# A change to a kernel

A Trainium2 kernel in raw Bass. Each change is traced through the code before it is run; then its result is given, and at the end why.

## The inputs

From the reference program:

~~~python
D_MODEL = 1024
BATCH = 1
SEQ = 256
DEPTH = 2
N_META = 16
EXPAND = 2
D_INNER = EXPAND * D_MODEL
BLOCK = 128
ROPE_THETA = 10000.0
EPS = 1e-6
NEG_INF = -1e30
MLA_HEADS = 8
MLA_Q_RANK = 384
MLA_KV_RANK = 256
MLA_NOPE = 128
MLA_ROPE = 64
MLA_QK = MLA_NOPE + MLA_ROPE
MLA_V = 128
MLA_WIDTH = MLA_HEADS * MLA_V
SWA_HEADS = 8
SWA_KV_HEADS = 2
SWA_REP = SWA_HEADS // SWA_KV_HEADS
SWA_HEAD_DIM = 128
SWA_WINDOW = 128
SWA_WIDTH = SWA_HEADS * SWA_HEAD_DIM
SWA_KV_WIDTH = SWA_KV_HEADS * SWA_HEAD_DIM
LRU_WIDTH = D_INNER
LRU_BLOCKS = 16
LRU_BLOCK_DIM = LRU_WIDTH // LRU_BLOCKS
LRU_C = 8.0
CONV_WIDTH = 4
CONV_PAD_LEFT = 2
CONV_PAD_RIGHT = 1
EVEN_SPLITS = (MLA_Q_RANK, MLA_KV_RANK, MLA_ROPE, SWA_WIDTH, SWA_KV_WIDTH, SWA_KV_WIDTH, D_INNER)
EVEN_IN = MLA_Q_RANK + MLA_KV_RANK + MLA_ROPE + SWA_WIDTH + 2 * SWA_KV_WIDTH + D_INNER
ODD_SPLITS = (LRU_WIDTH, D_INNER)
ODD_IN = LRU_WIDTH + D_INNER
N_EVEN = (DEPTH + 1) // 2
N_ODD = DEPTH // 2
CHUNK = 64
def setup_inputs(seed=0):
    out = dict(first_inputs(seed))
    for name, value in second_inputs(seed + 1).items():
        if name != "x":
            out[name + "_2"] = value
    return out
def setup_inputs(seed=0):
    import zlib
    import numpy as np
    out = dict(_drawn_inputs(seed))
    spreads = {}
    factors = {'norm_g': 7.154,
     'mla_g_q_lat': 8.0,
     'mla_g_kv_lat': 8.0,
     'mla_g_qn': 8.0,
     'mla_g_kn': 8.0,
     'swa_g_qn': 8.0,
     'swa_g_kn': 8.0,
     'swa_sink': 8.0,
     'lru_b_a': 64.0,
     'lru_b_x': 62.419,
     'lb_logits_2': 200.0,
     'hgrn_norm_2': 200.0,
     'lru_conv_b': 8.0,
     'ffn1_norm_2': 8.0,
     'ffn1_w_gate_2': 7.73,
     'ffn1_w_up_2': 7.203,
     'ffn1_w_down_2': 7.214,
     'mix_norm_2': 36.601,
     'pool_w_2': 5.001,
     'pool_scale_2': 51.553,
     'w_pool_proj_2': 4.983,
     'ffn2_norm_2': 8.0,
     'ffn2_w_gate_2': 7.696,
     'ffn2_w_up_2': 7.245,
     'ffn2_w_down_2': 7.247,
     'w_hgrn_proj_2': 3.05}
    for name, (base, spread) in spreads.items():
        noise = np.random.default_rng([zlib.crc32(name.encode()), seed]).standard_normal(out[name].shape)
        drawn = base * np.exp(spread * noise) if base else spread * noise
        out[name] = jnp.asarray(drawn.astype(out[name].dtype))
    for name, factor in factors.items():
        out[name] = (out[name] * factor).astype(out[name].dtype)
    return out
~~~

## The kernel

This version passes the check below. Parts that the changes do not touch are left out, as marked.

~~~python
from contextlib import ExitStack, contextmanager
import numpy as np
import concourse.bass as bass
from concourse import mybir
F32 = mybir.dt.float32
F32R = mybir.dt.float32r
U32 = mybir.dt.uint32
ALU = mybir.AluOpType
ACT = mybir.ActivationFunctionType
AX_X = mybir.AxisListType.X
P = 128
D = 1024
# ... lines 13 to 15 left out
T1 = N_META + SEQ
T2 = SEQ
EPS = 1e-6
# ... lines 19 to 96 left out
def odd_place(kind, n, q=0):
# ... lines 98 to 102 left out
NH = 8
# ... lines 104 to 118 left out
class Count:
    def __init__(self, eng, sem):
        self.eng, self.sem, self.base, self.k = eng, sem, 0, 0
    def up(self, ins):
        ins.then_inc(self.sem, 1)
        self.k += 1
    def wait(self):
        self.eng.wait_ge(self.sem, self.base + self.k)
    def step(self, ins):
        self.up(ins)
        self.wait()
# ... lines 130 to 138 left out
def program(nc, stream, x0, cols, rope, mats, band, levels, inv_count, out):
    slabs = stream.shape[0]
    ncols = cols.shape[1]
    with ExitStack() as ctx:
        def sb(name, shape, dt=F32):
            return ctx.enter_context(nc.sbuf_tensor(name, shape, dt))
        def sem(name):
            return ctx.enter_context(nc.semaphore(name))
        PS = ctx.enter_context(nc.psum_tensor("PS", [P, 8, 512], F32))
# ... lines 148 to 161 left out
        ones = sb("ones", [P, P])
        warm = sb("warm", [P, 2])
        lb = sb("lb", [P, 12, LAYERS, HEADS])
        sp = sb("sp", [P, 4, 32])
        rms = sb("rms", [P, 8])
        qscale = sb("qscale", [P, 2 * NH, 3])
# ... lines 168 to 173 left out
        work = sb("work", [P, 22464])
        taken = [0]
        def part(*dims):
            n = int(np.prod(dims))
            ap = work[:, taken[0]:taken[0] + n]
            taken[0] += n
            assert taken[0] <= work.shape[1], taken[0]
            if len(dims) == 2:
                return ap.rearrange("p (a b) -> p a b", a=dims[0])
            if len(dims) == 3:
                return ap.rearrange("p (a b c) -> p a b c", a=dims[0], b=dims[1])
            return ap
        QN, QR, KN, KR = part(NH, T1), part(4, T1), part(NH, T1), part(NH, T1)
        halves = part(2)
        QS, KS, G = part(NH, T1), part(2, T1), part(16, T1)
        PE_, SQPE, PER = part(T1), part(T1), part(T1)
        VM, VS = part(3, 1024), part(3, 256)
# ... lines 191 to 197 stand in the diff
        UR = zf[:, 6:8, :]
        ROT = [G[:, 12:14, :], G[:, 14:16, :]]
        zflat = zf[:, :, :].rearrange("p c t -> p (c t)")
        SB = [zflat[:, b * 3 * (T1 + 1):(b + 1) * 3 * (T1 + 1)].rearrange("p (a k) -> p a k", a=3) for b in range(2)]
        PT = [XG[:, :, :, :].rearrange("p a b t -> p (a b) t")[:, 0:3, :], TAB[:, 0:3, :]]
        maskR, identR = [hH[:, 0, :], hH[:, 1, :], hL[:, 0, :]], hL[:, 1, 0:P]
        MASK = work[:, at_xg + 3 * T1:at_xg + 6 * T1].rearrange("p (a t) -> p a t", a=3)
        taken[0] = 0
        XC = part(2, 4, T1)
        LA, LW, LI = part(2, 8, T1), part(2, 8, T1), part(2, 8, T1)
        GR, GS = part(2, 4, T2), part(4, T2)
        WL = part(WHOLE, SLAB)
        HS = zf[:, 0:2, :]
        taken[0] = 0
        lv = part(8, P)
        inv = part(4, T2)
        fz, Ee, Lg, Mx, Kt, Qt, Pf, Sf = (part(HD) for _ in range(8))
        Aa = part(2 * HEADS, P)
        Ab = Sf[:, 0:HEADS * P].rearrange("p (h s) -> p h s", s=P)
        V = Mx[:, :].rearrange("p (t n) -> p t n", t=2)
        og = part(HD)
        gt = part(16, T2)
        u, wa, wb = (part(4, POOL_PAD + T2) for _ in range(3))
        rsb, rsc = part(T2), part(2)
        nH, nL = YH[:, DC:2 * DC, :], YL[:, DC:2 * DC, :]
        dH, dL = YH[:, 0:4, 0:T2], YL[:, 0:4, 0:T2]
        pH, pL = YH[:, 4:8, 0:T2], YL[:, 4:8, 0:T2]
        M = fz
        landed = [sem(f"landed{i}") for i in range(RAW)]
        hi_ready, lo_ready, w_used = sem("hi_ready"), sem("lo_ready"), sem("w_used")
        x_loaded = [sem(f"x_loaded{j}") for j in range(4)]
        cols_loaded, ident_loaded, c_loaded, x_ready = sem("cols_loaded"), sem("ident_loaded"), sem("c_loaded"), sem("x_ready")
        consts, warm_ready, zeroed = sem("consts"), sem("warm_ready"), sem("zeroed")
        pair_ready = sem("pair_ready")
        sq_ready, ssq_ready, root_ready = sem("sq_ready"), sem("ssq_ready"), sem("root_ready")
        zf_ready, zhi_ready, zlo_ready = sem("zf_ready"), sem("zhi_ready"), sem("zlo_ready")
        sg_ready = sem("sg_ready")
        hf_ready, hhi_ready, hlo_ready = sem("hf_ready"), sem("hhi_ready"), sem("hlo_ready")
        dve_step, act_step, pool_step = sem("dve_step"), sem("act_step"), sem("pool_step")
        lb_d, lb_a = sem("lb_d"), sem("lb_a")
        tile_out, v_out = sem("tile_out"), sem("v_out")
        c2_loaded, u2_clear = sem("c2_loaded"), sem("u2_clear")
        job_out, m_loaded = sem("job_out"), sem("m_loaded")
        csq_ready, css_done, croot_ready = sem("csq_ready"), sem("css_done"), sem("croot_ready")
# ... lines 242 to 247 stand in the diff
        sp_d, sp_a = sem("sp_d"), sem("sp_a")
        whole_landed, out_used = [sem(f"whole_landed{i}") for i in range(WHOLE)], sem("out_used")
        tap_done, xc_ready, lru_done, lru_out = sem("tap_done"), sem("xc_ready"), sem("lru_done"), sem("lru_out")
        gs_ready, gp_ready, li_ready, la_ready, tau_ready, sw_ready = sem("gs_ready"), sem("gp_ready"), sem("li_ready"), sem("la_ready"), sem("tau_ready"), sem("sw_ready")
        oy_ready = sem("oy_ready")
        fsig_ready, logsig_ready, mixf_ready = sem("fsig_ready"), sem("logsig_ready"), sem("mixf_ready")
        ksig_ready, ps_ready, ex_ready = sem("ksig_ready"), sem("ps_ready"), sem("ex_ready")
        m_ready, lv_done, a_ready = sem("m_ready"), sem("lv_done"), sem("a_ready")
        d_ready, dhi_ready, dlo_ready = sem("d_ready"), sem("dhi_ready"), sem("dlo_ready")
        phi_ready, plo_ready = sem("phi_ready"), sem("plo_ready")
        o_done, osq_ready, oss_done, odiag_ready, ospread_done, oms_ready, oroot_ready = sem("o_done"), sem("osq_ready"), sem("oss_done"), sem("odiag_ready"), sem("ospread_done"), sem("oms_ready"), sem("oroot_ready")
        hg_ready, ghi_ready, glo_ready = sem("hg_ready"), sem("ghi_ready"), sem("glo_ready")
        mf_ready, mhi_ready, mlo_ready = sem("mf_ready"), sem("mhi_ready"), sem("mlo_ready")
        sums_ready = sem("sums_ready")
        xhi_done, xlo_done, xsq_ready, xss_ready = sem("xhi_done"), sem("xlo_done"), sem("xsq_ready"), sem("xss_ready")
        xss_done, xroot_ready, rsb_ready = sem("xss_done"), sem("xroot_ready"), sem("rsb_ready")
        ga_ready, up_ready, f_out = sem("ga_ready"), sem("up_ready"), sem("f_out")
# ... lines 265 to 283 left out
        def odd(k):
            return Slab(0, 0).at(E_SLABS + k)
        def highs(s):
            return s.n + 1
        RING_SOURCE, WHOLE_SOURCE = odd_source()
        def ring(kind, n):
            return odd(RING_ORDER.index((kind, n)))
        def odd_bank(kind, n, q=0):
            return odd_place(kind, n, q)[0]
        J_KS, J_K, J_Q, J_V, J_VS, J_END = 6, 12, 24, 36, 42, 45
        J_QS = (8, 9, 10, 11, 20, 21, 22, 23)
        EVEN_SOURCE = even_source()
        UNITS = [("pe", 0), ("sk", 0), ("sq", 0), ("sq", 1), ("mk", 0), ("mk", 1), ("sq", 2), ("mk", 2), ("sq", 3)]
        UNITS += [("mq", 0), ("mk", 3), ("mq", 1), ("mq", 2), ("mq", 3)]
        UNIT_AT = (7, 9, 11, 13, 14, 16, 17, 18, 19, 21, 22, 23, 24, 25)
        KEYS = ("sk", "mk")
        def y_slot(n):
# ... lines 301 to 308 stand in the diff
            for j in range(4):
                sp.dma_start(X[:, 2 * j:2 * j + 2, :], x0[:, 2 * j:2 * j + 2, :]).then_inc(x_loaded[j], 16)
            sp.dma_start(raw[:, 0, :], stream[0]).then_inc(landed[0], 16)
            sp.dma_start(C[:], cols).then_inc(cols_loaded, 16)
            for s in range(1, RAW):
# ... lines 314 to 321 stand in the diff
            def load(n):
                sp.wait_ge(lo_ready, n - RAW + 1)
                if n < E_SLABS:
                    source = EVEN_SOURCE[n]
                elif n < E_SLABS + O_RING:
                    source = E_SLABS + RING_SOURCE[n - E_SLABS]
                else:
                    source = n + WHOLE_SLABS + (n >= second)
                sp.dma_start(raw[:, n % RAW, :], stream[source]).then_inc(landed[n % RAW], 16)
            def turns(a, b, behind):
                with sp.Fori(a, b) as turn:
                    for s in range(RAW):
                        sp.wait_ge(lo_ready, turn * RAW + s - RAW + 1)
                        sp.dma_start(raw[:, s, :], stream[turn * RAW + s + behind]).then_inc(landed[s], 16)
            for n in range(RAW, first * RAW):
                load(n)
            turns(first, second // RAW, WHOLE_SLABS)
# ... lines 339 to 343 left out
            for c in range(DC):
                sp.wait_ge(out_ready, c + 1)
                sp.dma_start(out[:, c, :], zf[:, c, 0:T2]).then_inc(stored, 16)
            sp.wait_ge(stored, 16 * DC)
        @block.gpsimd
        def _(pool):
            step = Count(pool, pool_step)
            pool.memset(ones[:], 1.0).then_inc(consts, 1)
            pool.memset(warm[:], 1.0).then_inc(warm_ready, 1)
            pool.memset(stat[:], 0.0).then_inc(consts, 1)
            pool.memset(qscale[:], 1.0).then_inc(consts, 1)
            pool.memset(halves, 0.0).then_inc(zeroed, 1)
            pool.memset(KR, 0.0).then_inc(zeroed, 1)
            pool.wait_ge(zeroed, 2)
            for a in range(2):
                pool.memset(halves[64 * a:64 * a + 64, a:a + 1], 1.0).then_inc(zeroed, 1)
            pool.memset(SQPE[64:128], 0.0).then_inc(zeroed, 1)
            pool.wait_ge(zeroed, 5)
            pool.memset(fixed[:, 0:1], EPS).then_inc(consts, 1)
            pool.wait_ge(uout_ready, len(UNITS))
# ... lines 364 to 376 left out
            step.up(pool.memset(wa[:], 0.0))
# ... lines 378 to 382 left out
            for lay in range(LAYERS):
# ... lines 384 to 388 left out
                for g in range(4):
                    w = (wa, wb)[g % 2]
                    step.up(pool.tensor_tensor(w[:, g, B0:], w[:, g, B0:], inv[:, g, :], ALU.mult))
                step.wait()
# ... lines 393 to 404 left out
        def _(act):
# ... lines 406 to 473 left out
            def mixer(lay, e):
# ... lines 475 to 483 left out
                def later(k, slab=True):
# ... lines 485 to 489 left out
                    elif k < M_OG:
                        last = act.activation(u[:, k - M_U, POOL_PAD:], at, ACT.Copy)
                    elif k < M_G:
# ... lines 493 to 516 left out
                for h in range(4):
                    step.up(act.activation(heads(Pf, h), heads(Lg, h), ACT.Abs, bias=lb[:, 10, lay, h:h + 1]))
                step.wait()
# ... lines 520 to 542 left out
                for j, m in enumerate(LEVELS):
# ... lines 544 to 581 left out
            def unit_squares(i):
                kind, j = UNITS[i]
                b, pair = i % 2, slice(2 * j, 2 * j + 2)
                act.wait_ge(job_out, {"pe": 6, "sk": J_KS + 2, "sq": J_QS[2 * j + 1] + 1, "mk": J_K + 2 * j + 2, "mq": J_Q + 2 * j + 6}[kind])
                if i >= 2:
                    act.wait_ge(uss_done, i - 1)
                turned = [k for k in range(i % 2, i, 2) if UNITS[k][0] != "mk"]
                if kind != "mk" and turned:
                    act.wait_ge(uout_ready, turned[-1] + 1)
                if kind == "pe":
                    act.activation(SQPE[0:64], PE_[0:64], ACT.Square)
                    last = act.activation(XG[:, b, 0, :], PE_[:], ACT.Copy, scale=C[:, C_KR:C_KR + 1])
                elif kind == "mk":
                    last = act.activation(usq[b][:, 0:2, :], KN[:, pair, :], ACT.Square)
                elif kind == "mq":
                    act.activation(usq[b][:, 0:2, :], QN[:, pair, :], ACT.Square)
                    act.activation(usq[b][:, 2, :], QR[:, j, :], ACT.Square)
                    last = act.activation(XG[:, b, 0, :], QR[:, j, :], ACT.Copy, scale=C[:, C_QR:C_QR + 1])
                else:
                    src, g = (KS[:, 0:2, :], C_SK) if kind == "sk" else (QS[:, pair, :], C_SQ)
# ... lines 602 to 607 stand in the diff
                    act.wait_ge(ums_ready, k + 1)
                    act.activation(UR, RT[:], ACT.Sqrt).then_inc(uroot_ready, 1)
            def even_layer():
                for i in range(5):
                    job(even(i), [(i, cf[:, i, :], P, T1)])
                act.wait_ge(job_out, 5)
                for c in range(5):
                    act.activation(csq[:, c, :], cf[:, c, :], ACT.Square).then_inc(csq_ready, 1)
                job(even(E_PE), [(5, PE_[:], P, T1)])
                act.wait_ge(css_done, 2)
                act.activation(RT[:, 0, :], PS[:, 0, 0:T1], ACT.Sqrt, bias=eps_col, scale=1.0 / 384)
                act.activation(RT[:, 1, :], PS[:, 1, 0:T1], ACT.Sqrt, bias=eps_col, scale=1.0 / 256).then_inc(croot_ready, 1)
                def units_at(p):
                    if p + 1 in UNIT_AT:
                        unit_squares(UNIT_AT.index(p + 1))
                    if p in UNIT_AT:
                        unit_root(UNIT_AT.index(p))
# ... lines 625 to 640 left out
                for i, q in enumerate(Q_ORDER):
                    job(even(E_Q + i), [(J_Q + 2 * i + a, QN[:, 2 * q + a, :] if q < 4 else QR[:, 2 * q + a - 8, :], P, T1) for a in range(2)])
                    units_at(E_Q + i)
                for i in range(2):
                    job(even(E_V + i), [(J_V + 3 * i + t, VM[0:m, t, 512 * i:512 * i + 512], m, 512) for t, (_, m) in enumerate(ROWS)])
                    units_at(E_V + i)
                split(even(E_VS + LEAD))
                act.wait_ge(qms_ready, 1)
                act.activation(qscale[:], qscale[:], ACT.Sqrt).then_inc(qroot_ready, 1)
                job(even(E_VS + 1), [(J_VS + t, VS[0:m, t, :], m, 256) for t, (_, m) in enumerate(ROWS)])
                act.preload_act_table_set("exp_and_others")
                def exps(n):
# ... lines 653 to 655 left out
                    for t, (_, m) in enumerate(ROWS):
                        act.wait_ge(nb_ready, 3 * n + t + 1)
                        act.activation(SB[b][0:m, t, 0:T1], PS[0:m, t, 0:T1], ACT.Exp, bias=stat[0:m, b, 1, t:t + 1],
                                       scale=qscale[0:m, n, t:t + 1], accum_out=stat[0:m, b, 2, t:t + 1]).then_inc(e_done, 1)
# ... lines 660 to 689 left out
                for k in range(16):
# ... lines 691 to 693 left out
                    if k == 1:
                        act.wait_ge(sp_d, 1)
                        act.activation(sp[:, 1], sp[:, 0], ACT.Exp, scale=-1.0).then_inc(sp_a, 1)
# ... lines 697 to 702 left out
            def odd_layer():
# ... lines 704 to 732 left out
                def decay(g, r):
                    k = 4 * g + r
                    act.wait_ge(lru_out, 4 * k + 4)
                    for d in range(2):
                        n = 16 * d + k
                        last = act.activation(LA[:, g % 2, 2 * r + d, :], LW[:, g % 2, 2 * r + d, :], ACT.Exp, scale=sp[:, 1, n:n + 1],
                                              bias=sp[:, 1, n:n + 1])
                    last.then_inc(la_ready, 1)
                def tau(g, r):
                    k = 4 * g + r
                    act.wait_ge(la_ready, k + 1)
                    for d in range(2):
                        n = 16 * d + k
                        lw = LW[:, g % 2, 2 * r + d, :]
                        last = act.activation(lw, lw, ACT.Tanh, scale=sp[:, 3, n:n + 1], bias=sp[:, 3, n:n + 1])
# ... lines 748 to 809 left out
        def _(dve):
# ... lines 811 to 840 left out
            def residual(n, s, scale, j):
                if j < 3:
                    dve.wait_ge(sums_ready, 3 * n + j + 1)
                elif s is None:
# ... lines 845 to 911 left out
            def mixer(lay, e, col):
# ... lines 913 to 941 left out
                for h in range(4):
                    step.up(dve.tensor_scalar(heads(Mx, h), heads(Lg, h), lb[:, 8, lay, h:h + 1], lb[:, 7, lay, h:h + 1],
                                              ALU.add, ALU.max))
                split(base.at(7 + LEAD))
                for h in range(4):
                    step.up(dve.scalar_tensor_tensor(heads(Sf, h), heads(Lg, h), lb[:, 8, lay, h:h + 1], heads(fz, h),
                                                     ALU.add, ALU.subtract))
                split(base.at(8 + LEAD))
                step.wait()
# ... lines 951 to 964 left out
                for j, m in enumerate(LEVELS):
# ... lines 966 to 971 left out
                    mask = lv[:, j:j + 1, :].to_broadcast([P, 8, P])
# ... lines 973 to 977 left out
                    if j < 7:
                        dve.wait_ge(ps_ready, lay * 8 + j + 1)
                        sl, _ = tree(Sf, m)
                        pl, pr = tree(Pf, m)
                        B = HD // (2 * m)
                        step.step(dve.tensor_tensor(sl, sl, pr[:, :, m - 1:m].to_broadcast([P, B, m]), ALU.add))
                        dve.tensor_tensor(pr, pr, pl[:, :, m - 1:m].to_broadcast([P, B, m]), ALU.add).then_inc(ps_ready, 1)
# ... lines 985 to 992 left out
                step.up(dve.scalar_tensor_tensor(og[:], Ee[:], 1.0, og[:], ALU.add, ALU.mult))
# ... lines 994 to 1000 left out
                step.wait()
                dve.wait_ge(osq_ready, lay + 1)
                step.up(dve.tensor_tensor(og[:], og[:], PS[:, 2:4, :].rearrange("p b t -> p (b t)"), ALU.mult))
                dve.wait_ge(oss_done, lay + 1)
                dve.tensor_scalar(rms[:], PS[:, 0, 0:8], 4.0 / P, 4.0 * EPS, ALU.mult, ALU.add).then_inc(oms_ready, 1)
# ... lines 1006 to 1008 left out
                dve.tensor_tensor(Lg[:, :].rearrange("p (n t) -> p n t", t=P), ident[:, None, :].to_broadcast([P, 8, P]),
                                  rms[:, :, None].to_broadcast([P, 8, P]), ALU.mult).then_inc(odiag_ready, 1)
# ... lines 1011 to 1032 left out
            def first_parts():
                dve.scalar_tensor_tensor(sp[:, 0], lam, -1.0, lam, ALU.mult, ALU.max).then_inc(sp_d, 1)
                step.up(dve.tensor_scalar(C[:, C_BA:C_BA + 64], C[:, C_BA:C_BA + 64], 0.5, None, ALU.mult))
                LB = C[:, C2 + LAYERS * C_LAYER + DC:C2 + LAYERS * C_LAYER + DC + 8].rearrange("p (l h) -> p l h", l=LAYERS)
                step.step(dve.tensor_tensor(lb[:, 11, 0], LB[:, 0], LB[:, 1], ALU.max))
                step.up(dve.tensor_tensor(lb[:, 0, 0], LB[:, 0], lb[:, 11, 0], ALU.subtract))
                dve.tensor_tensor(lb[:, 0, 1], LB[:, 1], lb[:, 11, 0], ALU.subtract).then_inc(lb_d, 1)
            def middle_parts():
                dve.wait_ge(sp_a, 1)
                step.step(dve.tensor_scalar(sp[:, 2], sp[:, 1], 2.0, None, ALU.add))
                step.step(dve.reciprocal(sp[:, 2], sp[:, 2]))
                step.step(dve.tensor_tensor(sp[:, 1], sp[:, 1], sp[:, 2], ALU.mult))
                step.step(dve.tensor_tensor(sp[:, 2], sp[:, 1], sp[:, 1], ALU.mult))
                step.step(dve.tensor_scalar(sp[:, 3], sp[:, 2], 1.0 / 17, None, ALU.mult))
                for odd_n in (15, 13, 11, 9, 7, 5, 3):
                    step.step(dve.scalar_tensor_tensor(sp[:, 3], sp[:, 3], 1.0 / odd_n, sp[:, 2], ALU.add, ALU.mult))
                step.step(dve.scalar_tensor_tensor(sp[:, 3], sp[:, 3], 1.0, sp[:, 1], ALU.add, ALU.mult))
                step.step(dve.tensor_scalar(sp[:, 3], sp[:, 3], 4.0, None, ALU.mult))
                step.step(dve.tensor_scalar(sp[:, 2], lam, -2.0, 0.0, ALU.mult, ALU.max))
                step.step(dve.tensor_tensor(sp[:, 3], sp[:, 3], sp[:, 2], ALU.add))
                step.up(dve.tensor_scalar(sp[:, 1], sp[:, 3], -2.0, None, ALU.mult))
# ... lines 1054 to 1056 left out
                step.up(dve.tensor_tensor(lb[:, 3, 0], lb[:, 1, 0], lb[:, 2, 1], ALU.mult))
                step.step(dve.tensor_tensor(lb[:, 3, 1], lb[:, 1, 1], lb[:, 2, 1], ALU.mult))
                step.step(dve.tensor_tensor(lb[:, 2, 0], lb[:, 3, 0], lb[:, 3, 1], ALU.add))
                step.up(dve.tensor_tensor(lb[:, 4, 0], lb[:, 3, 0], lb[:, 3, 0], ALU.subtract))
                step.step(dve.tensor_tensor(lb[:, 4, 1], lb[:, 2, 0], lb[:, 3, 0], ALU.subtract))
                step.step(dve.tensor_scalar(lb[:, 9], lb[:, 4], -1.0, 1.0, ALU.mult, ALU.add))
                step.up(dve.tensor_scalar(lb[:, 5], lb[:, 4], 1e-18, None, ALU.max))
                dve.tensor_scalar(lb[:, 6], lb[:, 9], 1e-18, None, ALU.max).then_inc(lb_d, 1)
                step.up(dve.tensor_scalar(lb[:, 2], lb[:, 4], 0.0, NEVER, ALU.is_le, ALU.mult))
                step.step(dve.tensor_scalar(lb[:, 3], lb[:, 9], 0.0, NEVER, ALU.is_le, ALU.mult))
            def last_parts():
                dve.wait_ge(lb_a, 3)
                step.up(dve.tensor_tensor(lb[:, 7], lb[:, 7], lb[:, 2], ALU.add))
                step.step(dve.tensor_tensor(lb[:, 8], lb[:, 8], lb[:, 3], ALU.add))
                step.step(dve.tensor_tensor(lb[:, 10], lb[:, 8], lb[:, 7], ALU.subtract))
            def even_layer():
                def c_scale():
                    dve.wait_ge(croot_ready, 1)
                    step.step(dve.reciprocal(RT[:], RT[:]))
                    for c in range(5):
                        dve.scalar_tensor_tensor(cf[:, c, :], cf[:, c, :], C[:, C_CN + c:C_CN + c + 1], RT[:, c // 3, :],
                                                 ALU.mult, ALU.mult).then_inc(cf_ready, 1)
                def unit(i):
# ... lines 1080 to 1104 stand in the diff
                def finish(i, inverted=False):
                    kind, j = UNITS[i]
                    b, pair = i % 2, slice(2 * j, 2 * j + 2)
                    if kind in KEYS and not inverted:
                        invert(i, 0)
                        invert(i, 1)
                    if kind == "mk":
                        step.wait()
                        dve.scalar_tensor_tensor(KN[:, pair, :], KN[:, pair, :], gain[:], UR, ALU.mult, ALU.mult)
                        dve.tensor_tensor(KR[0:64, 2 * j, :], PER[0:64, :], UR[0:64, 0, :], ALU.mult)
# ... lines 1115 to 1121 stand in the diff
                            last = dve.tensor_tensor(QS[:, pair, :], ROT[b], XG[:, b], ALU.add)
                        else:
                            step.step(dve.tensor_tensor(ROT[b], ROT[b], XG[:, b], ALU.add))
                            last = dve.tensor_tensor(KS[:], ROT[b], UR, ALU.mult)
                    last.then_inc(uout_ready, 1)
                def finish_at(p):
                    if p - 1 in UNIT_AT:
                        finish(UNIT_AT.index(p - 1))
                for i in range(E_KS):
                    split(even(i + LEAD))
# ... lines 1132 to 1138 stand in the diff
                    if i and p - 1 in UNIT_AT and UNITS[i - 1][0] == "mk":
                        invert(i - 1, 0)
                        unit(i)
                        invert(i - 1, 1)
                        finish(i - 1, True)
                        split(even(p + LEAD))
                    else:
                        finish_at(p)
                        split(even(p + LEAD))
                        if i is not None:
                            unit(i)
                    if p == E_KS + 2:
                        for c in range(5):
                            dve.wait_ge(chi_ready, c + 1)
                            dve.tensor_tensor(cL[:, c, :], cf[:, c, :], f32(cH[:, c, :]), ALU.subtract).then_inc(clo_ready, 1)
                finish_at(E_VS)
                split(even(E_VS + LEAD))
                dve.wait_ge(uout_ready, len(UNITS))
                step.up(dve.tensor_scalar(qscale[:, 0:NH], qscale[:, 0:NH], 1.0 / 192, EPS, ALU.mult, ALU.add))
                dve.tensor_scalar(qscale[:, NH:], qscale[:, NH:], 1.0 / 128, EPS, ALU.mult, ALU.add).then_inc(qms_ready, 1)
                split(even(E_VS + 1 + LEAD))
                dve.wait_ge(qroot_ready, 1)
                step.step(dve.reciprocal(qscale[:], qscale[:]))
                step.up(dve.tensor_scalar(nsink[:], C[:, C_SINK:C_SINK + NH], -1.0, None, ALU.mult))
                step.up(dve.tensor_scalar(qscale[:, 0:NH], qscale[:, 0:NH], QK_SCALE[0], None, ALU.mult))
                step.step(dve.tensor_scalar(qscale[:, NH:], qscale[:, NH:], QK_SCALE[1], None, ALU.mult))
                step.step(dve.tensor_scalar(nq[:], qscale[:, NH:], -1.0, None, ALU.mult))
                def shift(n):
                    b, kind, h = n % 2, n // NH, n % NH
                    for t, (_, m) in enumerate(ROWS):
# ... lines 1169 to 1174 left out
                        else:
                            last = dve.scalar_tensor_tensor(stat[0:m, b, 1, t:t + 1], top, -1.0, qscale[0:m, n, t:t + 1], ALU.mult, ALU.mult)
                        last.then_inc(nb_ready, 1)
                def normalize(n):
# ... lines 1179 to 1183 left out
                    step.up(dve.reciprocal(stat[0:96, b, 0, 0:2], stat[0:96, b, 2, 0:2]))
                    step.step(dve.reciprocal(stat[0:80, b, 0, 2:3], stat[0:80, b, 2, 2:3]))
                    for t, (_, m) in enumerate(ROWS):
# ... lines 1187 to 1224 left out
            def odd_layer():
                def conv(g, r, slab=True):
# ... lines 1227 to 1231 left out
                    for k, to, at in ((0, xc[:, 2:], u[:, 0:T1 - 2]), (1, xc[:, 1:], u[:, 0:T1 - 1]), (3, xc[:, 0:T1 - 1], u[:, 1:])):
                        w = C_CW + 16 * k + n
                        last = dve.scalar_tensor_tensor(to, at, C[:, w:w + 1], to, ALU.mult, ALU.add)
# ... lines 1235 to 1245 left out
                def driven(g, r):
# ... lines 1247 to 1249 left out
                    dve.scalar_tensor_tensor(li, li, 1.0, XC[:, g % 2, r:r + 1, :].to_broadcast([P, 2, T1]),
                                             ALU.add, ALU.mult).then_inc(li_ready, 1)
                def weighed(g, r):
# ... lines 1253 to 1256 left out
                    step.up(dve.tensor_tensor(li, li, lw, ALU.mult))
                def scans(g, r):
                    n, gb = 4 * g + r, g % 2
                    step.wait()
                    step.up(dve.tensor_tensor_scan(HS[:, 0, :], LA[:, gb, 2 * r, :], LI[:, gb, 2 * r, :], 0.0, ALU.mult, ALU.add))
# ... lines 1262 to 1308 left out
            dve.tensor_tensor(Lg[:, 0:T2].rearrange("p (n t) -> p n t", t=P), ident[:, None, :].to_broadcast([P, 2, P]),
                              rsc[:, :, None].to_broadcast([P, 2, P]), ALU.mult).then_inc(odiag_ready, 1)
# ... lines 1311 to 1316 left out
        def _(pe):
            def mm3(to, s, k, xh, xl, start, stop):
                wh, wl = w_hi[:, s.slot, k * P:(k + 1) * P], w_lo[:, s.slot, k * P:(k + 1) * P]
                pe.matmul(to, wh, xh, start=start, stop=False, skip_group_check=True)
                pe.matmul(to, wh, xl, start=False, stop=False, skip_group_check=True)
                return pe.matmul(to, wl, xh, start=False, stop=stop, skip_group_check=True)
            def norm(v, T):
# ... lines 1324 to 1326 left out
                for j in range(4):
                    pe.wait_ge(pair_ready, 4 * v + j + 1)
                    last = pe.matmul(PS[:, 6, 0:T], ones[:], zf[:, 2 * j, 0:T], start=j == 0, stop=j == 3)
                last.then_inc(ssq_ready, 1)
                fill(12 if v == 0 else 8)
            def fill(n):
                for _ in range(n):
                    pe.matmul(PS[:, 7, 0:T2], ones[:], ones[:, None, :].to_broadcast([P, 2, P]), start=True, stop=True, skip_group_check=True)
            def beside(slabs, banks, v):
                pe.wait_ge(lo_ready, slabs[-1].n + 1)
                pe.wait_ge(root_ready, v + 1)
                for k in range(DC):
                    pe.wait_ge(zlo_ready, v * DC + k + 1)
                    for s, to in zip(slabs, banks):
                        last = mm3(to, s, k, zH[:, k, :], zL[:, k, :], k == 0, k == DC - 1)
                        if k == DC - 1:
                            last.then_inc(w_used, 1)
            def from_z(s, to, T=T2, xo=0):
                pe.wait_ge(lo_ready, s.n + 1)
                for k in range(DC):
                    last = mm3(to, s, k, zH[:, k, xo:xo + T], zL[:, k, xo:xo + T], k == 0, k == DC - 1)
# ... lines 1348 to 1358 left out
            def half(b):
# ... lines 1360 to 1362 left out
                    pe.wait_ge(job_out, j - 3)
                return PS[0:rows, 4 + j % 4, 0:width]
            def rows3(to, x, k, m0, m, s, at, width, start, stop):
                xh, xl = x[0][:, k, m0:m0 + m], x[1][:, k, m0:m0 + m]
                wh, wl = w_hi[:, s.slot, at:at + width], w_lo[:, s.slot, at:at + width]
                pe.matmul(to, xh, wh, start=start, stop=False, skip_group_check=True)
                pe.matmul(to, xh, wl, start=False, stop=False, skip_group_check=True)
                return pe.matmul(to, xl, wh, start=False, stop=stop, skip_group_check=True)
            def even_layer():
                beside([even(i) for i in range(FIRST)], [job(i) for i in range(FIRST)], 0)
                for i in range(FIRST, 6):
                    from_z(even(i), job(i), T1)
                for c in range(5):
                    pe.wait_ge(csq_ready, c + 1)
                    last = pe.matmul(PS[:, c // 3, 0:T1], ones[:], csq[:, c, :], start=(c in (0, 3)), stop=(c in (2, 4)))
                    if c in (2, 4):
                        last.then_inc(css_done, 1)
# ... lines 1380 to 1407 stand in the diff
                        unit(UNIT_AT.index(p))
# ... lines 1409 to 1415 stand in the diff
                    from_z(even(e_qs(i)), job(J_QS[i]), T1)
                    units_at(e_qs(i))
                for i in range(4):
                    swa_query(i)
                pe.wait_ge(clo_ready, 5)
                for i in range(2):
                    s = even(E_K + i)
                    pe.wait_ge(lo_ready, s.n + 1)
                    for a in range(4):
                        to = job(J_K + 4 * i + a)
                        for k in range(2):
                            last = mm3(to, s, 2 * a + k, cH[:, 3 + k, :], cL[:, 3 + k, :], k == 0, k == 1)
                    last.then_inc(w_used, 1)
                    units_at(E_K + i)
                for i in range(4, 8):
                    swa_query(i)
                for i in range(6):
                    s = even(E_Q + i)
                    pe.wait_ge(lo_ready, s.n + 1)
                    for a in range(2):
                        to = job(J_Q + 2 * i + a)
                        for k in range(3):
                            last = mm3(to, s, 3 * a + k, cH[:, k, :], cL[:, k, :], k == 0, k == 2)
                    last.then_inc(w_used, 1)
                    units_at(E_Q + i)
                for i in range(2):
                    s = even(E_V + i)
                    pe.wait_ge(lo_ready, s.n + 1)
                    for t, (m0, m) in enumerate(ROWS):
                        to = job(J_V + 3 * i + t, m, 512)
                        for k in range(2):
                            last = rows3(to, (cH, cL), 3 + k, m0, m, s, k * 512, 512, k == 0, k == 1)
                    last.then_inc(w_used, 1)
                    units_at(E_V + i)
                for i in range(2):
                    s = even(E_VS + i)
                    pe.wait_ge(lo_ready, s.n + 1)
                    for t, (m0, m) in enumerate(ROWS):
                        to = job(J_VS + t, m, 256)
                        for c in range(4):
                            last = rows3(to, (zH, zL), 4 * i + c, m0, m, s, c * 256, 256, i == 0 and c == 0, i == 1 and c == 3)
                    last.then_inc(w_used, 1)
                pe.wait_ge(uout_ready, len(UNITS))
                pe.wait_ge(job_out, J_END)
                def scores(n):
# ... lines 1461 to 1463 left out
                    for t, (m0, m) in enumerate(ROWS):
                        if n:
                            pe.wait_ge(e_done, 3 * (n - 1) + t + 1)
                        to = PS[0:m, t, 0:T1]
                        if kind == 0:
                            pe.matmul(to, QN[:, h, m0:m0 + m], KN[:, h, :], start=True, stop=False)
                            last = pe.matmul(to, QR[:, h // 2, m0:m0 + m], KR[:, h, :], start=False, stop=True)
                        else:
                            pe.matmul(to, QS[:, h, m0:m0 + m], KS[:, h // 4, :], start=True, stop=False)
                            last = pe.matmul(to, identR[:, 0:m], maskR[t], start=False, stop=True)
                        last.then_inc(s_done, 1)
                def turned(n):
# ... lines 1476 to 1479 left out
                    for kt, (k0, km) in enumerate(ROWS):
                        for t, (m0, m) in enumerate(ROWS):
                            last = pe.transpose(PS[0:km, 3 + kt, m0:m0 + m], SB[b][0:m, t, k0:k0 + km], ident[0:m, 0:m])
                    last.then_inc(t_done, 1)
                def values(n):
# ... lines 1485 to 1488 left out
                    for kt, (k0, km) in enumerate(ROWS):
# ... lines 1490 to 1499 left out
                for k in range(16):
# ... lines 1501 to 1503 left out
                    for m in (0, 1, 2, 3, 4, 5, 7, 6) if k == 0 else range(DC):
                        if k == 0:
                            if m == 0:
                                pe.wait_ge(e_done, 3 * 2 * NH)
                            elif m == 3:
                                values(2 * NH - 1)
                            elif m == 7:
                                pe.wait_ge(gate_ready, 2 * NH)
                            elif m == 6:
# ... lines 1513 to 1517 left out
            def odd_layer():
                def tile(kind, n, q=0, width=T1):
                    bank, older = odd_place(kind, n, q)
                    if older:
# ... lines 1522 to 1524 left out
                        elif was == "gate":
# ... lines 1526 to 1565 left out
            def enter(base, e, banks, columns=False):
# ... lines 1567 to 1575 left out
                if columns:
                    for t in range(2):
                        pe.matmul(PS[:, 1, t:t + 1], zf[:, 0, t * P:(t + 1) * P], ones[:, 0:1], start=True, stop=True)
                pe.matmul(PS[:, 0, 0:T2], ones[:], zf[:, 0, 0:T2], start=True, stop=True).then_inc(xss_done, 1)
# ... lines 1580 to 1585 left out
            def ffn(base, f0, e):
# ... lines 1587 to 1592 left out
                down(base.at(ffn_d(0)), *half(0), True, False)
                with pe.Fori(0, FF // 2 - 1) as i:
                    for b in range(2):
# ... lines 1596 to 1600 left out
                        down(g.at(2), *half(1 - b), False, False)
                pe.wait_ge(hlo_ready, f0 + FF)
                down(base.at(FFN_SLABS - 1), *half(1), False, True)
            def mixer(lay, e):
                base = layer_slab(lay, K_MIX)
                def project(k, j, first=False):
# ... lines 1607 to 1609 left out
                    elif j >= 4:
# ... lines 1611 to 1644 left out
                for j, m in enumerate(LEVELS):
# ... lines 1646 to 1668 left out
                for h in range(HEADS):
                    to = PS[:, 2 + h // 2, (h % 2) * T2:(h % 2 + 1) * T2]
                    vh = V[:, :, h * P:(h + 1) * P]
                    pe.matmul(to[:, 0:P], vh[:, 0, :], Aa[:, 2 * h, :], start=True, stop=True, skip_group_check=True)
                    pe.matmul(to[:, P:2 * P], vh[:, 0, :], Ab[:, h, :], start=True, stop=False, skip_group_check=True)
                    last = pe.matmul(to[:, P:2 * P], vh[:, 1, :], Aa[:, 2 * h + 1, :], start=False, stop=True, skip_group_check=True)
# ... lines 1675 to 1677 left out
                for n in range(8):
                    last = pe.matmul(PS[:, 0, n:n + 1], Lg[:, n * P:(n + 1) * P], ones[:, 0:1], start=True, stop=True)
# ... lines 1680 to 1682 left out
                for b in range(2):
                    last = pe.matmul(PS[:, b, :], ones[:], Lg[:, b * 512:(b + 1) * 512], start=True, stop=True)
# ... lines 1685 to 1687 left out
                for m in range(DC + 1):
# ... lines 1689 to 1703 left out
                    if m:
                        pe.wait_ge(mlo_ready, lay * DC + m)
                        down(base.at(mix_o(m - 1)), *half(1 - b), m == 1, m == DC)
# ... lines 1707 to 1716 left out
            for c in range(DC):
                pe.wait_ge(xsq_ready, LAYERS * 12 + c // 2 + 1)
                for t in range(2):
                    last = pe.matmul(PS[:, 4, t:t + 1], zf[:, c, t * P:(t + 1) * P], ones[:, 0:1], start=(c == t == 0),
# ... lines 1721 to 1723 left out
            pe.matmul(PS[:, 5, 0:T2], ones[:], Lg[:, 0:T2], start=True, stop=True).then_inc(ospread_done, 1)
# ... lines 1725 to 1734 left out
def _filled(tiles):
    slab = np.zeros((P, 8, P), np.float32)
    for i, t in enumerate(tiles):
# ... lines 1738 to 1767 left out
def _ffn_slabs(gate, up, down):
    g, u, d = _tiles(gate), _tiles(up), _rows(down)
# ... lines 1770 to 1804 left out
def _constants():
    rope = np.zeros((P, 4, T1), np.float32)
    for i, dim in enumerate((64, 128)):
# ... lines 1808 to 1811 left out
    mats = np.zeros((P, 3, P), np.float32)
    i = np.arange(P)
    for c, dim in enumerate((64, 128)):
        first = i % dim < dim // 2
        mats[i[first] + dim // 2, c, i[first]] = -1.0
        mats[i[~first] - dim // 2, c, i[~first]] = 1.0
    mats[i, 2, i] = 1.0
# ... lines 1819 to 1822 left out
    for t, (m0, m) in enumerate(ROWS):
        band[0:m, t] = bias[m0:m0 + m]
# ... lines 1825 to 1827 left out
    for j, m in enumerate(LEVELS[:-1]):
# ... lines 1829 to 1831 left out
    return rope, mats, band, levels, np.ascontiguousarray(np.broadcast_to(inv[None], (P, 4, T2)))
def kernel(**inputs):
# ... lines 1834 to 1844 left out
    rope, mats, band, levels, inv_count = _constants()
    arrays = {"stream": np.stack(slabs), "x0": x0, "cols": _parameters(a), "rope": rope, "mats": mats, "band": band,
# ... lines 1847 to 1853 left out
~~~

## The check

Each version is built for the chip and then run in the instruction-level simulator with its race detector on. The run must end, and the outputs must be finite and agree with the reference within bounds. A version can fail by a data race, a semaphore race, a deadlock, NaN or inf, wrong values, a read of memory that it has not written, or a refusal by the build. The simulator fills memory that was never written with NaN and refuses most reads of bytes that still belong to an earlier tile.

## Change 1, to the kernel above

~~~diff
--- before.py
+++ after.py
@@ -191,7 +191,6 @@
         at_xg = taken[0]
         XG, RT = part(2, 2, T1), part(2, T1)
         TAB = part(4, T1)
-        swap64, swap128 = part(P), part(P)
         cf = G[:, 0:5, :]
         csq = zf
         usq = [zf[:, 3 * b:3 * b + 3, :] for b in range(2)]
@@ -242,6 +241,7 @@
         cf_ready, chi_ready, clo_ready = sem("cf_ready"), sem("chi_ready"), sem("clo_ready")
         usq_ready, uss_done, ums_ready, uroot_ready, uout_ready = sem("usq_ready"), sem("uss_done"), sem("ums_ready"), sem("uroot_ready"), sem("uout_ready")
         us_read, qms_ready, qroot_ready = sem("us_read"), sem("qms_ready"), sem("qroot_ready")
+        swapped = [sem(f"swapped{b}") for b in range(2)]
         ga_tanh, gate_ready, mr_ready, sink_done, s_done, nb_ready, e_done, p_ready = sem("ga_tanh"), sem("gate_ready"), sem("mr_ready"), sem("sink_done"), sem("s_done"), sem("nb_ready"), sem("e_done"), sem("p_ready")
         t_done, pt_ready, pv_done = sem("t_done"), sem("pt_ready"), sem("pv_done")
         y_ready, yhi_ready, ylo_ready = sem("y_ready"), sem("yhi_ready"), sem("ylo_ready")
@@ -301,8 +301,10 @@
             return (n + NH) % (2 * NH)
         def roots_before(i):
             return sum(kind in KEYS for kind, _ in UNITS[:i])
-        def turns_before(i):
-            return sum(kind != "mk" for kind, _ in UNITS[:i])
+        def reads_before(i):
+            return sum(kind not in KEYS for kind, _ in UNITS[:i])
+        def swaps_up_to(i):
+            return sum({"mk": 0, "pe": 4, "mq": 4, "sk": 2, "sq": 2}[kind] for kind, _ in UNITS[i % 2:i + 1:2])
         block = ctx.enter_context(nc.Block())
         @block.sync
         def _(sp):
@@ -314,8 +316,6 @@
                 sp.dma_start(raw[:, s, :], stream[s]).then_inc(landed[s], 16)
             sp.dma_start(ident[:], mats[:, 2, :]).then_inc(ident_loaded, 16)
             sp.dma_start(TAB[:], rope).then_inc(c_loaded, 16)
-            for i, m in enumerate((swap64, swap128)):
-                sp.dma_start(m, mats[:, i, :]).then_inc(c_loaded, 16)
             first = -(-(E_SLABS + O_RING) // RAW)
             second = E_SLABS + O_RING + USED
             loads = second + USED + LEAD - 1
@@ -602,6 +602,14 @@
                     act.activation(usq[b][:, 0:2, :], src, ACT.Square)
                     last = act.activation(XG[:, b, :, :], src, ACT.Copy, scale=C[:, g:g + 1])
                 last.then_inc(usq_ready, 1)
+                if kind != "mk":
+                    act.wait_ge(usq_ready, i + 1)
+                    half = 32 if kind in ("pe", "mq") else 64
+                    heads_in = slice(0, 1) if half == 32 else slice(0, 2)
+                    for m0 in range(0, P, 2 * half):
+                        m1, m2 = m0 + half, m0 + 2 * half
+                        act.dma_start(ROT[b][m0:m1, heads_in, :], XG[m1:m2, b, heads_in, :]).then_inc(swapped[b], 16)
+                        act.dma_start(ROT[b][m1:m2, heads_in, :], XG[m0:m1, b, heads_in, :]).then_inc(swapped[b], 16)
             def unit_root(i):
                 if UNITS[i][0] in KEYS:
                     k = roots_before(i)
@@ -1080,25 +1088,29 @@
                     kind, j = UNITS[i]
                     b = i % 2
                     dve.wait_ge(uss_done, i + 1)
+                    a0 = 2 * b
                     if kind in KEYS:
                         if kind == "mk":
-                            dve.scalar_tensor_tensor(RT[:], PS[:, 0:2, 0:T1], 1.0 / 192, SQPE[:, None, :].to_broadcast([P, 2, T1]),
+                            dve.scalar_tensor_tensor(RT[:], PS[:, a0:a0 + 2, 0:T1], 1.0 / 192, SQPE[:, None, :].to_broadcast([P, 2, T1]),
                                                      ALU.mult, ALU.add).then_inc(ums_ready, 1)
                         else:
                             dve.wait_ge(cf_ready, 5)
-                            dve.tensor_scalar(RT[:], PS[:, 0:2, 0:T1], 1.0 / 128, EPS, ALU.mult, ALU.add).then_inc(ums_ready, 1)
+                            dve.tensor_scalar(RT[:], PS[:, a0:a0 + 2, 0:T1], 1.0 / 128, EPS, ALU.mult, ALU.add).then_inc(ums_ready, 1)
                     elif kind == "pe":
-                        step.step(dve.tensor_scalar(SQPE[:], PS[:, 0, 0:T1], 1.0 / 192, EPS, ALU.mult, ALU.add))
+                        dve.tensor_scalar(SQPE[:], PS[:, a0, 0:T1], 1.0 / 192, EPS, ALU.mult, ALU.add).then_inc(us_read, 1)
+                        dve.wait_ge(us_read, 1)
                     else:
                         n = 2 * j if kind == "mq" else NH + 2 * j
-                        dve.tensor_copy(qscale[0:96, n:n + 2, 0:2], PS[0:96, 0:2, 0:2])
-                        dve.tensor_copy(qscale[0:80, n:n + 2, 2:3], PS[0:80, 0:2, 2:3])
-                    if kind in ("pe", "mq"):
-                        dve.tensor_tensor(ROT[b][:, 0, :], PS[:, 2, 0:T1], TAB[:, 1, :], ALU.mult).then_inc(us_read, 1)
-                        step.up(dve.tensor_tensor(XG[:, b, 0, :], XG[:, b, 0, :], TAB[:, 0, :], ALU.mult))
-                    elif kind != "mk":
-                        dve.tensor_tensor(ROT[b], PS[:, 2:4, 0:T1], TAB[:, 3:4, :].to_broadcast([P, 2, T1]), ALU.mult).then_inc(us_read, 1)
-                        step.up(dve.tensor_tensor(XG[:, b], XG[:, b], TAB[:, 2:3, :].to_broadcast([P, 2, T1]), ALU.mult))
+                        dve.tensor_copy(qscale[0:96, n:n + 2, 0:2], PS[0:96, a0:a0 + 2, 0:2])
+                        dve.tensor_copy(qscale[0:80, n:n + 2, 2:3], PS[0:80, a0:a0 + 2, 2:3]).then_inc(us_read, 1)
+                    if kind != "mk":
+                        dve.wait_ge(swapped[b], 16 * swaps_up_to(i))
+                        if kind in ("pe", "mq"):
+                            step.up(dve.tensor_tensor(ROT[b][:, 0, :], ROT[b][:, 0, :], TAB[:, 1, :], ALU.mult))
+                            step.up(dve.tensor_tensor(XG[:, b, 0, :], XG[:, b, 0, :], TAB[:, 0, :], ALU.mult))
+                        else:
+                            step.up(dve.tensor_tensor(ROT[b], ROT[b], TAB[:, 3:4, :].to_broadcast([P, 2, T1]), ALU.mult))
+                            step.up(dve.tensor_tensor(XG[:, b], XG[:, b], TAB[:, 2:3, :].to_broadcast([P, 2, T1]), ALU.mult))
                 def invert(i, a):
                     dve.wait_ge(uroot_ready, roots_before(i) + 1)
                     step.up(dve.reciprocal(UR[:, a, :], UR[:, a, :]))
@@ -1115,7 +1127,6 @@
                         last = dve.tensor_tensor(KR[64:128, 2 * j + 1, :], PER[64:128, :], UR[64:128, 1, :], ALU.mult)
                     else:
                         step.wait()
-                        dve.wait_ge(us_read, turns_before(i) + 1)
                         if kind in ("pe", "mq"):
                             last = dve.tensor_tensor(PER[:] if kind == "pe" else QR[:, j, :], ROT[b][:, 0, :], XG[:, b, 0, :], ALU.add)
                         elif kind == "sq":
@@ -1132,7 +1143,10 @@
                 step.up(dve.tensor_tensor(gain[:], C[:, C_QN:C_QN + 1], C[:, C_KN:C_KN + 1], ALU.mult))
                 split(even(E_KS + LEAD))
                 c_scale()
-                dve.wait_ge(c_loaded, 16 * 3)
+                dve.wait_ge(c_loaded, 16)
+                for part_of, m0, m1 in ((3, 0, 64), (1, 0, 32), (1, 64, 96)):
+                    step.up(dve.tensor_scalar(TAB[m0:m1, part_of, :], TAB[m0:m1, part_of, :], -1.0, None, ALU.mult))
+                step.wait()
                 dve.wait_ge(consts, 4)
                 for p in range(E_KS + 1, E_VS):
                     i = UNIT_AT.index(p) if p in UNIT_AT else None
@@ -1380,28 +1394,24 @@
                 def unit(i):
                     kind, j = UNITS[i]
                     b = i % 2
-                    if i and UNITS[i - 1][0] == "mk":
-                        pe.wait_ge(ums_ready, roots_before(i))
-                    elif i:
-                        pe.wait_ge(us_read, turns_before(i))
+                    a0 = 2 * b
+                    if i >= 2 and UNITS[i - 2][0] in KEYS:
+                        pe.wait_ge(ums_ready, roots_before(i - 1))
+                    elif i >= 2:
+                        pe.wait_ge(us_read, reads_before(i - 1))
                     pe.wait_ge(usq_ready, i + 1)
                     if kind in ("mq", "sq"):
                         for a in range(2):
                             for t, (m0, m) in enumerate(ROWS):
-                                to = PS[0:m, a, t:t + 1]
-                                pe.matmul(to, usq[b][:, a, m0:m0 + m], ones[:, 0:1], start=True, stop=(kind == "sq"))
+                                to = PS[0:m, a0 + a, t:t + 1]
+                                last = pe.matmul(to, usq[b][:, a, m0:m0 + m], ones[:, 0:1], start=True, stop=(kind == "sq"))
                                 if kind == "mq":
-                                    pe.matmul(to, usq[b][:, 2, m0:m0 + m], halves[:, a:a + 1], start=False, stop=True)
+                                    last = pe.matmul(to, usq[b][:, 2, m0:m0 + m], halves[:, a:a + 1], start=False, stop=True)
                     elif kind in KEYS:
                         for a in range(2):
-                            last = pe.matmul(PS[:, a, 0:T1], ones[:], usq[b][:, a, :], start=True, stop=True)
+                            last = pe.matmul(PS[:, a0 + a, 0:T1], ones[:], usq[b][:, a, :], start=True, stop=True)
                     else:
-                        pe.matmul(PS[:, 0, 0:T1], ones[:], SQPE[:], start=True, stop=True)
-                    if kind in ("pe", "mq"):
-                        last = pe.matmul(PS[:, 2, 0:T1], swap64, XG[:, b, 0, :], start=True, stop=True)
-                    elif kind != "mk":
-                        for a in range(2):
-                            last = pe.matmul(PS[:, 2 + a, 0:T1], swap128, XG[:, b, a, :], start=True, stop=True)
+                        last = pe.matmul(PS[:, a0, 0:T1], ones[:], SQPE[:], start=True, stop=True)
                     last.then_inc(uss_done, 1)
                 def units_at(p):
                     if p in UNIT_AT:
@@ -1409,7 +1419,6 @@
                 for i in range(2):
                     from_z(even(E_KS + i), job(J_KS + i), T1)
                     if i == 0:
-                        pe.wait_ge(c_loaded, 16 * 3)
                         pe.wait_ge(croot_ready, 1)
                     units_at(E_KS + i)
                 def swa_query(i):
~~~

### Trace

1. Hunks, in order.
   - swap64/swap128 leave `work`.
   - Two semaphores `swapped[b]` are added.
   - `turns_before` becomes `reads_before`, and `swaps_up_to` is new.
   - Two constant loads on `c_loaded` go away.
   - ACT issues SBUF-to-SBUF DMAs XG[b] -> ROT[b].
   - DVE `unit` reads banks a0, a0+1 with a0 = 2*(i%2), moves the `us_read` increment, and multiplies ROT in place.
   - DVE `finish` loses its us_read wait.
   - DVE waits `c_loaded` 16 and negates parts of TAB 1 and 3.
   - PE `unit` uses the banks at a0, waits on unit i-2, and drops the swap matmuls.
   - The PE wait on c_loaded goes.

2. Layout. swap64 and swap128 were the last parts before the views. `at_xg` is taken before XG, and MASK reaches at_xg+6*T1, which is exactly XG (4*T1) plus RT (2*T1). After the views comes `taken[0] = 0`, so no later part moves. No printed line still names swap64 or swap128. `work` shrinks in use, so there is no space question.

3. Does the DMA read a finished XG[b]? A DMA issued from ACT does not wait for ACT's datapath. The code has `last.then_inc(usq_ready, 1)` on the XG activation, then `act.wait_ge(usq_ready, i + 1)`. Each unit adds one, so at i=0 the wait is 1, at i=6 it is 7, and at i=13 it is 14. In all three non-mk branches `last` is the XG write. Closed by that wait.

4. Does the DMA move the right rows?
   - half=64: m0=0 only, giving ROT[0:64] <- XG[64:128] and ROT[64:128] <- XG[0:64], two heads, 2 DMAs.
   - half=32: m0=0 and 64, giving 0:32 <- 32:64, 32:64 <- 0:32, 64:96 <- 96:128 and 96:128 <- 64:96, one head, 4 DMAs.

   The old matrix had `mats[i[first] + dim // 2, c, i[first]] = -1.0`, so output row i in the first half was -x[i+dim/2], and a second-half row was +x[i-dim/2]. The rows agree and the sign is missing. Shapes are [64,2,T1] and [32,1,T1] on both sides, all F32 SBUF with partitions in dim 0 only. That is a plain HWDGE copy from ACT with no cast, which is legal.

5. Is the sign restored in the right table? ROT multiplies TAB 1 for pe/mq and TAB 3 for sk/sq. The new loop negates (3, 0:64), (1, 0:32) and (1, 64:96), exactly the first halves. TAB 0 and 2 multiply the unswapped XG and stay. The loop runs once, outside the p loop, and `step.wait()` precedes the first unit. TAB has landed: c_loaded now receives one DMA, and the wait is 16. The other printed wait, 16*3 on PE, is removed in the same diff. It guarded swap64/swap128, and PE reads no TAB in the printed unit. Signs and count both hold.

6. The swapped counts. Even parity indices:
   - 0 pe 4
   - 2 sq 2, total 6
   - 4 mk, none
   - 6 sq 2, total 8
   - 8 sq 2, total 10
   - 10 mk, none
   - 12 mq 4, total 14

   Odd parity:
   - 1 sk 2
   - 3 sq, total 4
   - 5 and 7 mk
   - 9 mq, total 8
   - 11 mq 12
   - 13 mq 16

   DVE waits 16 times those totals. The Trainium skill on DMA warns that two DMAs in flight sharing a semaphore can satisfy an intermediate value early. Can unit 2's DMAs start while unit 0's are in flight? ACT waits `uout_ready >= turned[-1] + 1`, which is 1 for i=2. DVE reaches that increment only after its wait at 64. For i=6, turned[-1]=2 and the wait is 3; for i=13, turned[-1]=11 and the wait is 12. Only one unit's batch per parity is ever outstanding, and the wait takes the batch's full sum. No ambiguity results.

7. Reuse of ROT[b] and XG[b]. Overwriting XG[b] at unit i needs the old DMA and the DVE reads to be over, and the same uout_ready wait gives both. DVE's in-place write of XG[b] follows the swapped wait, so the DMA has finished reading. ROT is G[12:16] and cf is G[0:5]: disjoint. A later gate write into G comes after the units; its lines are partly left out, but uout_ready reaches 14 only after every ROT read.

8. Same-engine hazard on DVE: finish reads ROT and XG, both written by `step.up`. Its first act in the non-mk branch is `step.wait()`, covering both multiplies. For sk, invert's reciprocals are also counted, and the ROT sum has step.step before the UR multiply. When an mk is finished after unit(i), its step.wait simply waits for more. The removed us_read wait guarded the ROT multiply, which is now counted in step. SQPE for pe formerly used step.step; now it increments us_read and waits 1, and the pe unit makes the first increment of us_read.

9. PSUM reuse, the old banks 0-1 for every unit becoming two pairs. Unit 2 overwrites 0-1: UNITS[0]=pe is not a key, so PE waits us_read >= reads_before(1)=1. Unit 3: UNITS[1]=sk, ums_ready >= roots_before(2)=1. Unit 6: UNITS[4]=mk, ums_ready >= roots_before(5)=2 (sk, mk0). Unit 8: UNITS[6]=sq2, us_read >= reads_before(7)=4 (pe, sq0, sq1, sq2). Unit 13: UNITS[11]=mq1, reads_before(12)=7 (pe, four sq, mq0, mq1). All include exactly unit i-2. The increments sit on the last PSUM read: RT op, SQPE op, or the second qscale copy, with DVE strictly FIFO.

10. A first-use check on the banks: unit 0 writes bank 0, which ACT read for RT; `croot_ready` still precedes it. Unit 1 writes 2-3; jobs use 4+j%4, csq sums 0-1, norm and fill 6-7. Old unit 0 wrote bank 2 with no more waiting. PE in one pair while DVE reads the other is a different bank, so no collision. After the units, scores wait uout_ready 14.

11. Accumulation bits: for mq each column starts and is closed by the halves matmul before the next start=True clears the bank, so no open group is cut. `last` is set in every branch and is the final matmul, so uss_done covers the unit. DVE reads rows 0:96 in columns 0-1 and 0:80 in column 2, all written per ROWS.

12. Does looser PE order break usq or RT? usq[b] is rewritten after `uss_done >= i-1`, which is unit i-2's matmuls. RT is written only by DVE, whose order against uroot_ready is unchanged: invert(i-1,0) waits for the root before unit(i). SQPE is read by PE in unit 0 and written after uss_done 1.

13. Could it stall? PE unit(i) needs DVE unit(i-2). DVE unit(i) needs PE unit(i) and ACT's DMAs. ACT squares(i) needs uss_done i-1 and an older finish, as before. Every PE wait is weaker than the one it replaced, and the DMA waits on nothing after usq_ready. No cycle forms. Two extra semaphores leave the printed names below the 256 on the core, of which some are reserved.

14. Weighing: no fault was found. The riskiest access is the ACT-queue DMA into ROT[b] beside DVE's in-place work; `act.wait_ge(uout_ready, turned[-1] + 1)` and `dve.wait_ge(swapped[b], 16 * swaps_up_to(i))` close it. The remainder is left-out lines that might touch TAB or c_loaded. The forecast is a pass.

Verdict before the run: it passes the check (chance of passing: 88 in 100).

### Result

The version passed the check. It also gave the right result on a Trainium2 chip.

## Why change 1 passed

A near version failed with a semaphore race:

~~~text
SemaphoreRace: Activation (I-558) increments semaphore 151:swapped from 64 to 80 and is not ordered after DVE (I-2862)'s wait for it >= 64, which can be met by Activation (I-530) (incremented it to 16), Activation (I-531) (incremented it to 32), Activation (I-532) (incremented it to 48), Activation (I-533) (incremented it to 64) and also by Activation (I-531) (incremented it to 32), Activation (I-532) (incremented it to 48), Activation (I-533) (incremented it to 64) and this update: on hardware the wait may pass after either.
~~~

From that version to this one:

~~~diff
--- before.py
+++ after.py
@@ -241,5 +241,6 @@
         cf_ready, chi_ready, clo_ready = sem("cf_ready"), sem("chi_ready"), sem("clo_ready")
         usq_ready, uss_done, ums_ready, uroot_ready, uout_ready = sem("usq_ready"), sem("uss_done"), sem("ums_ready"), sem("uroot_ready"), sem("uout_ready")
-        us_read, swapped, qms_ready, qroot_ready = sem("us_read"), sem("swapped"), sem("qms_ready"), sem("qroot_ready")
+        us_read, qms_ready, qroot_ready = sem("us_read"), sem("qms_ready"), sem("qroot_ready")
+        swapped = [sem(f"swapped{b}") for b in range(2)]
         ga_tanh, gate_ready, mr_ready, sink_done, s_done, nb_ready, e_done, p_ready = sem("ga_tanh"), sem("gate_ready"), sem("mr_ready"), sem("sink_done"), sem("s_done"), sem("nb_ready"), sem("e_done"), sem("p_ready")
         t_done, pt_ready, pv_done = sem("t_done"), sem("pt_ready"), sem("pv_done")
@@ -303,6 +304,6 @@
         def reads_before(i):
             return sum(kind not in KEYS for kind, _ in UNITS[:i])
-        def swaps_before(i):
-            return sum({"mk": 0, "pe": 4, "mq": 4, "sk": 2, "sq": 2}[kind] for kind, _ in UNITS[:i])
+        def swaps_up_to(i):
+            return sum({"mk": 0, "pe": 4, "mq": 4, "sk": 2, "sq": 2}[kind] for kind, _ in UNITS[i % 2:i + 1:2])
         block = ctx.enter_context(nc.Block())
         @block.sync
@@ -608,6 +609,6 @@
                     for m0 in range(0, P, 2 * half):
                         m1, m2 = m0 + half, m0 + 2 * half
-                        act.dma_start(ROT[b][m0:m1, heads_in, :], XG[m1:m2, b, heads_in, :]).then_inc(swapped, 16)
-                        act.dma_start(ROT[b][m1:m2, heads_in, :], XG[m0:m1, b, heads_in, :]).then_inc(swapped, 16)
+                        act.dma_start(ROT[b][m0:m1, heads_in, :], XG[m1:m2, b, heads_in, :]).then_inc(swapped[b], 16)
+                        act.dma_start(ROT[b][m1:m2, heads_in, :], XG[m0:m1, b, heads_in, :]).then_inc(swapped[b], 16)
             def unit_root(i):
                 if UNITS[i][0] in KEYS:
@@ -1104,5 +1105,5 @@
                         dve.tensor_copy(qscale[0:80, n:n + 2, 2:3], PS[0:80, a0:a0 + 2, 2:3]).then_inc(us_read, 1)
                     if kind != "mk":
-                        dve.wait_ge(swapped, 16 * swaps_before(i + 1))
+                        dve.wait_ge(swapped[b], 16 * swaps_up_to(i))
                         if kind in ("pe", "mq"):
                             step.up(dve.tensor_tensor(ROT[b][:, 0, :], ROT[b][:, 0, :], TAB[:, 1, :], ALU.mult))
~~~

The weakest place is the count DVE takes before `dve.wait_ge(swapped[b], 16 * swaps_up_to(i))`. Each DMA adds 16 in parts as its engines finish, so the Trainium skill on DMA says two DMAs in flight on one semaphore can meet an intermediate count early.

The near version had one `swapped` for both parities. Unit 0 (pe) issues 4 DMAs, and DVE waits for 64. Unit 1 (sk) has an empty `turned` and `i < 2`, so ACT issues its copies without waiting for unit 0's finish. The message shows exactly this: I-558 takes `swapped` from 64 to 80, unordered after DVE's wait for 64, which I-531 to I-533 plus I-558 could also meet. I-558 is likely unit 1's first copy.

With `swapped[b]`, unit 1 counts on the other semaphore. Within one parity, `act.wait_ge(uout_ready, turned[-1] + 1)` holds the next batch until DVE has finished the previous rotated unit, which lies after its swapped wait. Unit 2 waits for 1, unit 6 for 3, unit 9 for 4 and unit 13 for 12. Every DVE wait takes the full sum of its parity: 4, 6, 8, 10, 14 and 2, 4, 8, 12, 16 copies. The rule is stated by both the skill page and the message.

The trace in hindsight. The forecast was right. Step 6 decided it: it asked whether a second batch could be in flight on the same semaphore and closed that with the `uout_ready` wait, per parity. Recounting its totals, the `turned` waits and the PSUM thresholds of step 9 (1, 1, 2, 4, 7) gives the same numbers. A statement in step 12 is false: it says that RT is written only by DVE, but ACT also writes it in `act.activation(RT[:, 0, :], PS[:, 0, 0:T1], ACT.Sqrt, ...)` and the line after it. Those writes come before `croot_ready`, on which DVE waits before its first unit, so the conclusion of step 12 stands. Step 7 rested partly on left-out gate lines and step 11 on the unprinted `ROWS`; step 14 kept a doubt about unseen uses of TAB or `c_loaded`. The simulator pass settles these for the check; the stated right result on a Trainium2 chip supports them there.

To carry over. When compute is replaced by DMAs whose completions a cumulative wait counts, check that every later DMA on that semaphore is issued only after the earlier wait has been passed, or after the increments that it counts have all arrived. Double-buffered batches that may overlap, each waited for by its own count, need a semaphore per buffer.
